# A change to a kernel

A Trainium2 kernel in Tile for eight cores. Each change is traced through the code before it is run; then its result is given, and at the end why.

## The inputs

From the reference program:

~~~python
D_MODEL = 1024
BATCH = 1
SEQ = 512
DEPTH = 2
GRID_W = 64
CTX_LEN = 256
Q_BLOCK = 128
ROPE_BASE = 10000.0
EPS = 1e-6
A_HEADS = 4
A_HD = 64
A_VD = 2 * A_HD
B_HEADS = 8
B_NOPE = 64
B_ROPE = 32
B_QK = B_NOPE + B_ROPE
B_VD = 64
B_QLORA = 384
B_KVLORA = 256
POOL_WINDOWS = (2, 4, 8, 16)
POOL_GROUP = 128
C_WIDTH = len(POOL_WINDOWS) * POOL_GROUP
D_WIDTH = 512
N_BRANCH = 4
BRANCH_W = 512
D_FF = 4 * D_MODEL
IN_SIZES = (2 * A_HEADS * A_HD, 2 * A_HEADS * A_HD, A_HEADS * A_VD,
            B_QLORA, B_KVLORA, B_ROPE,
            C_WIDTH,
            D_WIDTH, D_WIDTH, D_WIDTH,
            N_BRANCH * D_MODEL)
D_IN = sum(IN_SIZES)
kernel_name = 'hybrid_parallel_gated_diffusion_block'
_drawn_inputs = setup_float32
def setup_float32(seed: int = 0) -> dict:
    key = jax.random.key(0)
    ks = jax.random.split(key, 26)
    f32 = jnp.float32
    def nrm(k, shape, scale):
        return jax.random.normal(k, shape, f32) * scale
    def gain(k, shape, noise=0.05):
        return 1.0 + nrm(k, shape, noise)
    return {
        'x': nrm(ks[0], (BATCH, SEQ, D_MODEL), 1.0),
        'c': nrm(ks[1], (BATCH, D_MODEL), 1.0),
        'ctx': nrm(ks[2], (BATCH, CTX_LEN, D_MODEL), 1.0),
        'c_ctx': nrm(ks[3], (D_MODEL,), 1.0),
        'w_mod': nrm(ks[4], (DEPTH, D_MODEL, 6 * D_MODEL), D_MODEL ** -0.5),
        'b_mod': nrm(ks[5], (DEPTH, 6 * D_MODEL), 0.02),
        'g_norm1': gain(ks[6], (DEPTH, D_MODEL)),
        'g_norm2': gain(ks[7], (DEPTH, D_MODEL)),
        'w_in': nrm(ks[8], (DEPTH, D_MODEL, D_IN), D_MODEL ** -0.5),
        'gq_a': gain(ks[9], (DEPTH, A_HD)),
        'gk_a': gain(ks[10], (DEPTH, A_HD)),
        'lam_a': nrm(ks[11], (DEPTH, 4, A_HD), 0.1),
        'g_sub_a': gain(ks[12], (DEPTH, A_VD)),
        'g_cq': gain(ks[13], (DEPTH, B_QLORA)),
        'w_uq': nrm(ks[14], (DEPTH, B_QLORA, B_HEADS * B_QK), B_QLORA ** -0.5),
        'g_ckv': gain(ks[15], (DEPTH, B_KVLORA)),
        'w_ukv': nrm(ks[16], (DEPTH, B_KVLORA, B_HEADS * (B_NOPE + B_VD)), B_KVLORA ** -0.5),
        'gq_b': gain(ks[17], (DEPTH, B_QK)),
        'gk_b': gain(ks[18], (DEPTH, B_QK)),
        'w_pool': nrm(ks[19], (DEPTH, len(POOL_WINDOWS), POOL_GROUP, POOL_GROUP), POOL_GROUP ** -0.5),
        's_pool': gain(ks[20], (DEPTH, C_WIDTH), 0.1),
        'w_conv': nrm(ks[21], (DEPTH, 3, D_WIDTH), 3 ** -0.5),
        'w_branch': nrm(ks[22], (DEPTH, N_BRANCH, BRANCH_W, D_MODEL), BRANCH_W ** -0.5),
        'w_o': nrm(ks[23], (DEPTH, D_MODEL, D_MODEL), D_MODEL ** -0.5),
        'w_ff1': nrm(ks[24], (DEPTH, D_MODEL, D_FF), D_MODEL ** -0.5),
        'w_ff2': nrm(ks[25], (DEPTH, D_FF, D_MODEL), D_FF ** -0.5),
    }
def setup_float32(seed=0):
    import zlib
    import numpy as np
    out = dict(_drawn_inputs(seed))
    spreads = {}
    factors = {'gq_a': 8.0,
     'gk_a': 8.0,
     'lam_a': 3.855,
     'g_sub_a': 4.611,
     'g_cq': 8.0,
     'g_ckv': 8.0,
     'gq_b': 8.0,
     'gk_b': 8.0}
    for name, (base, spread) in spreads.items():
        noise = np.random.default_rng([zlib.crc32(name.encode()), seed]).standard_normal(out[name].shape)
        drawn = base * np.exp(spread * noise) if base else spread * noise
        out[name] = jnp.asarray(drawn.astype(out[name].dtype))
    for name, factor in factors.items():
        out[name] = (out[name] * factor).astype(out[name].dtype)
    return out
def setup_inputs():
    return {k: jnp.asarray(v).astype(jnp.bfloat16) for k, v in setup_float32(0).items()}
~~~

## The kernel

This version passes the check below. Parts that the changes do not touch are left out, as marked.

~~~python
import math
import numpy as np
import concourse.bass as bass
from concourse import mybir
from concourse.kernels.custom_comms import mesh
F32 = mybir.dt.float32
F16 = mybir.dt.float16
BF16 = mybir.dt.bfloat16
ACT = mybir.ActivationFunctionType
ALU = mybir.AluOpType
AX = mybir.AxisListType
G8 = [list(range(8))]
EPS = 1e-6
O_QA, O_KA, O_VA, O_CQ, O_CKV, O_KR, O_POOL, O_PB, O_PC, O_PX, O_G = (
# ... lines 15 to 70 left out
def kernel(tc, ins, outs):
    nc = tc.nc
    V, S, P, T = nc.vector, nc.scalar, nc.gpsimd, nc.tensor
# ... lines 74 to 79 left out
    with contextlib.ExitStack() as st:
        st.enter_context(tc.manual_schedule(engines={mybir.EngineType.SP, mybir.EngineType.Pool}))
# ... lines 82 to 90 left out
        def big(which=None):
            if which is None:
                which = order[0][turn[0] % len(order[0])]
                turn[0] += 1
            return pb.tile([128, 1024], F32, tag="p" + which, name="big")
        def tpt():
            return pt.tile([128, 1024], F16, tag="tp", name="tp")
        def tps():
            return pt.tile([128, 512], F32, tag="tp", name="tps")
        def kp(a):
            return a.rearrange("(k p) n -> p k n", p=128)
        def load_mod(l, W, eng, dep=None):
# ... lines 103 to 122 left out
        def load_qkv(l, W, eng, a, b, step=4):
# ... lines 124 to 139 left out
        def load_u(l, W, eng, dep=None):
# ... lines 141 to 185 left out
            w1 = ap.tile([128, 8, 512], BF16, tag="R13", name="wf1")
# ... lines 187 to 194 left out
        W, Wn = {}, {}
# ... lines 196 to 208 left out
        eps = cp.tile([128, 1], F32, name="eps")
# ... lines 210 to 222 left out
        def rstd_act(out, src, parts, g, scale, mid=None):
# ... lines 224 to 226 left out
        def mods_own(W):
            ps = tps()
            pv = ps[:, 0:24].rearrange("p (i c) -> p i c", i=6)
            for i in range(6):
                for k in range(8):
                    T.matmul(pv[:, i, :], lhsT=W["mod"][k // 4][:, k % 4, i * 128:(i + 1) * 128], rhs=cT[:, k, :], start=(k == 0), stop=(k == 7))
# ... lines 233 to 236 left out
            V.tensor_tensor(msum[:], mown[:], pvv[:, :, :, 1], ALU.add)
            V.tensor_tensor(mown[:], msum[:], W["bmod"][:].unsqueeze(2).to_broadcast([128, 6, 2]), ALU.add)
            return mown
        def mods_gather(l, W, mown):
            mg = ap.tile([128, 8, 12], F32, tag="mg%d" % l, name="mg")
            mesh.tile_mesh_allgather_device(tc, mg[:], mown[:].rearrange("p i b -> p (i b)"), "R p f -> S p R f", replica_groups=G8)
            mv = mg[:].rearrange("p r f -> p (r f)").rearrange("p (a k b) -> p a k b", a=6, b=2)
            AB = ap.tile([128, 2, 8, 2], F32, tag="AB%d" % l, name="AB")
            for z, i in ((0, 1), (1, 4)):
                tmp = sm.tile([128, 8, 2], F32, tag="ab_t", name="ab_t")
                V.tensor_scalar(tmp[:], mv[:, i], 1.0, None, ALU.add)
                V.tensor_tensor(AB[:, z], tmp[:], W["gn"][:, z, :].unsqueeze(2).to_broadcast([128, 8, 2]), ALU.mult)
            return mv, AB
        def gt_rep(mv, z):
# ... lines 251 to 253 left out
            P.tensor_scalar(rep[:, :, 0:64], mv[:, i, :, 0:1].to_broadcast([128, 8, 64]), sc, None, ALU.mult)
            P.tensor_scalar(rep[:, :, 64:96], mv[:, i, :, 1:2].to_broadcast([128, 8, 32]), sc, None, ALU.mult)
            return rep
        def gt_mm(rep, z, gt, tag):
            pg = big(tag)
            for k in range(8):
                T.matmul(pg[0:96, k * 128:(k + 1) * 128], lhsT=rep[:, k, :], rhs=ident[:], start=True, stop=True)
            S.copy(gt[:, z, 0:512], pg[0:96, 0:512])
            V.tensor_copy(gt[:, z, 512:1024], pg[0:96, 512:1024])
        def row_rstd(xh, nt):
# ... lines 264 to 266 left out
            for h, xp in enumerate(xh):
                w = xp.shape[-1]
                S.activation(scr[0:nt, o:o + w], xp, ACT.Square, scale=1024 ** -0.5, accum_out=ss[0:nt, h:h + 1])
                o += w
            sv = sm.tile([128, 1], F32, tag="ssv", name="ssv")
            if len(xh) == 2:
                V.tensor_tensor(sv[0:nt], ss[0:nt, 0:1], ss[0:nt, 1:2], ALU.add)
            else:
                V.tensor_scalar(sv[0:nt], ss[0:nt, 0:1], ss[0:nt, 1:2], ss[0:nt, 2:3], ALU.add, ALU.add)
# ... lines 276 to 278 left out
        def modulate16(xt, rstd, mv, AB, z, sh, nt, hT, hx=None, after=None):
            xn = t1_.tile([96, 1024], F16, tag="xn", name="xn")
            V.tensor_scalar(xn[0:nt, 0:512], xt[0:nt, 0:512], rstd, None, ALU.mult)
            S.activation(xn[0:nt, 512:1024], xt[0:nt, 512:1024], ACT.Copy, scale=rstd)
            tva = tpt()[:].rearrange("p (k c) -> p k c", k=8)
            tvb = tpt()[:].rearrange("p (k c) -> p k c", k=8)
            for k in range(8):
                tv = tva if k < 6 else tvb
                T.transpose(tv[:, k, 0:nt], xn[0:nt, k * 128:(k + 1) * 128], ident[0:nt, 0:nt])
            segs = [(0, 64, 0)] + ([(64, 96, 1)] if nt == 96 else [])
            for k in (6, 7):
                for a, b, c in segs:
                    S.activation(hT[:, k, a:b], tvb[:, k, a:b], ACT.Identity, scale=AB[:, z, k, c:c + 1], bias=mv[:, sh, k, c:c + 1])
            for g, k0, k1 in ((0, 0, 4), (1, 4, 6)):
                for a, b, c in segs:
# ... lines 294 to 296 left out
                    V.tensor_tensor(tw, tva[:, k0:k1, a:b], AB[:, z, k0:k1, c:c + 1].to_broadcast([128, k1 - k0, n]), ALU.mult)
                    V.tensor_tensor(hT[:, k0:k1, a:b], tw, mv[:, sh, k0:k1, c:c + 1].to_broadcast([128, k1 - k0, n]), ALU.add)
# ... lines 299 to 305 left out
        def gate_load(dst, dep):
            P.tensor_copy(dst, dep)
# ... lines 308 to 314 left out
        for l in range(2):
# ... lines 316 to 318 left out
            NT = 768 if L0 else 512
            ntile = 6 if L0 else 4
            nhl = 2 if L0 else 1
            mv, AB = mods[l]
            gb = W["gb"]
            ident96 = ident[0:96, 0:96]
# ... lines 325 to 327 left out
            if L0:
# ... lines 329 to 332 left out
                V.scalar_tensor_tensor(dlo[:], ident[0:96, 0:96], rs, dhi[:], ALU.mult, ALU.subtract)
                hLo = ap.tile([128, 8, 96], F16, tag="hLo", name="hLo")
                ph = big("C")
                pv = ph[:].rearrange("p (k c) -> p k c", k=8)
                for k in range(8):
                    T.matmul(pv[:, k, 0:96], lhsT=x0[:, k * 128:(k + 1) * 128], rhs=dhi[:], start=True, stop=False)
                    T.matmul(pv[:, k, 0:96], lhsT=x0[:, k * 128:(k + 1) * 128], rhs=dlo[:], start=False, stop=True)
                for k0 in (0, 4):
                    ks = slice(k0, k0 + 4)
                    t = tp_.tile([128, 4, 96], F32, tag="h0_t", name="h0_t")
                    for a, b, c in ((0, 64, 0), (64, 96, 1)):
                        n = b - a
                        V.tensor_tensor(t[:, :, a:b], pv[:, ks, a:b], AB[:, 0, ks, c:c + 1].to_broadcast([128, 4, n]), ALU.mult)
                        V.tensor_tensor(t[:, :, a:b], t[:, :, a:b], mv[:, 0, ks, c:c + 1].to_broadcast([128, 4, n]), ALU.add)
                    S.copy(hT[:, ks, :], t[:])
                    (P if k0 == 0 else V).tensor_tensor(hLo[:, ks, :], t[:], hT[:, ks, :], ALU.subtract)
                mesh.tile_mesh_allgather_device(tc, hg[:], hT[:].rearrange("p k c -> p (k c)"), "R p f -> S p R f", replica_groups=G8)
# ... lines 350 to 358 left out
            else:
# ... lines 360 to 362 left out
                mesh.tile_mesh_allgather_device(tc, hg[:], hx[:].rearrange("p k c -> p (k c)"), "R p f -> S p R f", replica_groups=G8)
# ... lines 364 to 367 left out
            P.tensor_tensor(C2[:], rope[:, 0:64].unsqueeze(1).to_broadcast([96, 2, 64]), gb2, ALU.mult)
            P.tensor_tensor(S2[:, :, 0:32], rope[:, 64:96].unsqueeze(1).to_broadcast([96, 2, 32]), gb2[:, :, 32:64], ALU.mult)
            P.tensor_tensor(S2[:, :, 32:64], rope[:, 96:128].unsqueeze(1).to_broadcast([96, 2, 32]), gb2[:, :, 0:32], ALU.mult)
            CB = ap.tile([96, 2, 32], F32, tag="CB", name="CB")
            SB = ap.tile([96, 2, 32], F32, tag="SB", name="SB")
            for z, o in ((0, 192), (1, 288)):
                P.tensor_tensor(CB[:, z], rope[:, 128:160], gb[:, o:o + 32], ALU.mult)
                P.tensor_tensor(SB[:, z, 0:16], rope[:, 160:176], gb[:, o + 16:o + 32], ALU.mult)
                P.tensor_tensor(SB[:, z, 16:32], rope[:, 176:192], gb[:, o:o + 16], ALU.mult)
            gnp = ap.tile([96, 64], F32, tag="gnp", name="gnp")
            P.tensor_tensor(gnp[:], gb[:, 128:192], gb[:, 224:288], ALU.mult)
            lp = ap.tile([128, 2, 64], F32, tag="lamp", name="lamp")
            ltv = W["lam"][:].rearrange("p (a b) -> p a b", a=4)
            P.tensor_tensor(lp[:], ltv[:, 0:4:2, :], ltv[:, 1:4:2, :], ALU.mult)
# ... lines 382 to 384 left out
            S.activation(le[:], ls[:], ACT.Exp)
            nlam = sm.tile([128, 1], F32, tag="nlam", name="nlam")
            V.tensor_tensor(nlam[:], le[:, 1:2], le[:, 0:1], ALU.subtract)
            V.tensor_scalar(nlam[:], nlam[:], -lam_init, None, ALU.add)
# ... lines 389 to 392 left out
            def own_proj(ps, a, b, lo):
                n = b - a
                for k in range(8):
                    T.matmul(ps[0:96, 0:n], lhsT=hT[:, k, :], rhs=wq[:, k, a:b], start=(k == 0), stop=(k == 7 and not lo))
                if lo:
                    for k in range(8):
                        T.matmul(ps[0:96, 0:n], lhsT=hLo[:, k, :], rhs=wq[:, k, a:b], start=False, stop=(k == 7))
            def colproj(ps, c0, c1, po=0):
                m = c1 - c0
                for k in range(8):
                    T.matmul(ps[po:po + m, 0:512], lhsT=w2[:, k, c0:c1], rhs=hgv[:, :, k, 0:64], start=(k == 0), stop=(k == 7))
                    if L0:
                        T.matmul(ps[po:po + m, 512:768], lhsT=w2[:, k, c0:c1], rhs=hgv[:, :, k, 64:96], start=(k == 0), stop=(k == 7))
            if L0:
                QA, KA, EA = 0, 96, 480
                QB, KB, EB = 0, 192, 576
            else:
                QA, KA, EA = 0, 32, 128
                QB, KB, EB = 0, 64, 256
            exsA = ap.tile([128, 8, EA], F16, tag="e1a", name="exsA")
            exsB = ap.tile([96, 8, EB], F16, tag="e1b", name="exsB")
            vs = ap.tile([96, 8, 256], F16, tag="vsh2", name="vs")
            vsv = vs[:].rearrange("p (h s) f -> p h s f", s=2)
            ptmp = ap.tile([96, 2048], F32, tag="e2b", name="ptmp")
            tt1, tt2 = ptmp[:, 0:1024], ptmp[:, 1024:2048]
            p1 = big("A")
            own_proj(p1[:, 0:512], O_CQ, O_CQ + 384, L0)
            own_proj(p1[:, 512:1024], O_CKV, O_CKV + 288, L0)
            p2 = big("B")
            own_proj(p2[:, 0:512], O_KA, O_KA + 512, L0)
            own_proj(p2[:, 512:1024], O_QA, O_QA + 512, L0)
            sqt = ap.tile([96, 1024], F32, tag="t6", name="sqt")
            ss3 = sm.tile([96, 3], F32, tag="ss3", name="ss3")
            for j, (a, b) in enumerate(((0, 384), (512, 768), (768, 800))):
                S.activation(sqt[:, a:b], p1[0:96, a:b], ACT.Square, scale=(b - a) ** -0.5, accum_out=ss3[:, j:j + 1])
            rs3 = sm.tile([96, 3], F32, tag="rs3", name="rs3")
            rstd_act(rs3[:], ss3[:], 96, 3, 1.0)
            lat16 = ap.tile([96, nhl, 640], F16, tag="mprod", name="lat16")
            if L0:
                latn = ap.tile([96, 640], F32, tag="qBg", name="latn")
                for (a, b, o, j) in ((0, 384, 0, 0), (512, 768, 384, 1)):
                    V.scalar_tensor_tensor(latn[:, o:o + b - a], p1[0:96, a:b], rs3[:, j:j + 1], gb[:, 320 + o:320 + o + b - a], ALU.mult, ALU.mult)
                    S.copy(lat16[:, 0, o:o + b - a], latn[:, o:o + b - a])
                    V.tensor_tensor(lat16[:, 1, o:o + b - a], latn[:, o:o + b - a], lat16[:, 0, o:o + b - a], ALU.subtract)
            else:
                for (a, b, o, j) in ((0, 384, 0, 0), (512, 768, 384, 1)):
                    V.scalar_tensor_tensor(lat16[:, 0, o:o + b - a], p1[0:96, a:b], rs3[:, j:j + 1], gb[:, 320 + o:320 + o + b - a], ALU.mult, ALU.mult)
            kB = ap.tile([96, 8, nhl, 96], F16, tag="kBms", name="kB")
            kr = sm.tile([96, 3, 32], F32, tag="kr", name="kr")
            V.scalar_tensor_tensor(kr[:, 0], p1[0:96, 768:800], rs3[:, 2:3], CB[:, 1], ALU.mult, ALU.mult)
            V.scalar_tensor_tensor(kr[:, 1, 0:16], p1[0:96, 784:800], rs3[:, 2:3], SB[:, 1, 0:16], ALU.mult, ALU.mult)
            V.scalar_tensor_tensor(kr[:, 1, 16:32], p1[0:96, 768:784], rs3[:, 2:3], SB[:, 1, 16:32], ALU.mult, ALU.mult)
            krt = sm.tile([96, 2, 32], F16, tag="krt", name="krt")
            P.tensor_tensor(kr[:, 2], kr[:, 0], kr[:, 1], ALU.add)
            P.tensor_copy(krt[:, 0], kr[:, 2])
            if L0:
# ... lines 449 to 456 stand in the diff
            p2v = p2[0:96, :].rearrange("p (z g d) -> p z g d", z=2, d=64)
            ssA16 = sm.tile([96, 16], F32, tag="ss16", name="ss16")
            V.reduce_sum(ssA16[:], sqt[:].rearrange("p (g d) -> p g d", d=64), AX.X)
            rsA16 = sm.tile([96, 16], F32, tag="rs16", name="rs16")
            rstd_act(rsA16[:], ssA16[:], 96, 16, 1.0 / 64)
            v1 = tt1.rearrange("p (z g d) -> p z g d", z=2, d=64)
            v2 = tt2.rearrange("p (z g d) -> p z g d", z=2, d=64)
# ... lines 464 to 566 stand in the diff
                r1 = tt2[:, 0:256].rearrange("p (h d) -> p h d", d=32)
                r2 = tt2[:, 256:512].rearrange("p (h d) -> p h d", d=32)
                for half in range(2):
                    src = pq[0:96, half * 512:half * 512 + 384].rearrange("p (g d) -> p g d", d=96)
                    hs = slice(half * 4, half * 4 + 4)
                    rb = rsB[:, half * 4:half * 4 + 4].unsqueeze(2).to_broadcast([96, 4, 64])
                    V.tensor_tensor(b1[:, hs] if L0 else qB[:, hs, 0, 0:64], src[:, :, 0:64], rb, ALU.mult)
                    if L0:
                        S.copy(qB[:, hs, 0, 0:64], b1[:, hs])
# ... lines 576 to 584 stand in the diff
                    V.tensor_tensor(r1, r1, r2, ALU.add)
# ... lines 586 to 606 stand in the diff
                    for j in range(4 * nhl):
                        T.transpose(tb[0:96, j * 96:(j + 1) * 96], kB[:, hp * 4 + j // nhl, j % nhl, :], ident96)
                    n = 2 * nhl * 96
                    src = tb[0:96, 0:2 * n].rearrange("p (j c) -> p j c", j=2)
                    dst = exsB[:, hp * 4:hp * 4 + 4, KB:KB + n].rearrange("p (j s) c -> p j s c", s=2)
# ... lines 612 to 617 stand in the diff
                        T.transpose(tb[0:96, j * 96:(j + 1) * 96], qB[:, hp * 4 + j // nhl, j % nhl, :], ident96)
                    src = tb[0:96, 0:4 * nhl * 96].rearrange("p (j a c) -> p j a c", j=2, a=2 * nhl)
                    dst = exsB[:, hp * 4:hp * 4 + 4, QB:QB + 2 * nhl * qb].rearrange("p (j s) (a c) -> p j s a c", s=2, c=qb)
                    for s_ in range(2):
                        cpy = V.tensor_copy if hp else S.copy
                        cpy(dst[:, :, s_, :, 0:32], src[:, :, :, 32 * s_:32 * s_ + 32])
                        if L0:
# ... lines 625 to 637 stand in the diff
                    last = t in (3, 5)
                    o = py[0:64, t * 128:(t + 1) * 128]
                    dia = 0 if first else (2 if last else 1)
                    T.matmul(o, lhsT=d16[:, t, :], rhs=band[:, dia, :], start=True, stop=False)
                    if not first:
# ... lines 643 to 652 stand in the diff
                cac2 = ap.tile([128, 768], F32, tag="macc", name="cac2")
                for a, b, o in segs:
                    n = b - a
                    V.tensor_scalar(cacc[64:128, a:b], uc[64:128, o:o + n], wcf[64:128, 1:2], None, ALU.mult)
                    V.scalar_tensor_tensor(cac2[64:128, a:b], uc[64:128, o - 1:o - 1 + n], wcf[64:128, 0:1], cacc[64:128, a:b], ALU.mult, ALU.add)
                    V.scalar_tensor_tensor(cacc[64:128, a:b], uc[64:128, o + 1:o + 1 + n], wcf[64:128, 2:3], cac2[64:128, a:b], ALU.mult, ALU.add)
                V.tensor_tensor(ycp[64:128, :], cacc[64:128, 0:NT], pbp[64:128, 0:NT], ALU.mult)
                nA = 384 if L0 else 256
                yg = ap.tile([128, 8 * (NT + 2 * nA)], F16, tag="R34", name="yg")
# ... lines 662 to 673 stand in the diff
            mesh.tile_mesh_allgather_device(tc, ygc, ycp[:], "R p f -> S p R f", replica_groups=G8)
            load_f1(l, W, nc.sync)
            load_wo(l, W, nc.sync)
            qBg = ap.tile([96, 2, nhl, nA], F16, tag="qBg", name="qBg")
            qAg = ap.tile([128, nhl, nA], F16, tag="qAg", name="qAg")
            for m in range(nhl):
                cpy = P.tensor_copy if m else V.tensor_copy
                cpy(qAg[:, m, 0:256].rearrange("p (r i) -> p r i", i=32), exA[:, :, QA + m * 48:QA + m * 48 + 32])
                if L0:
                    cpy(qAg[:, m, 256:384].rearrange("p (r i) -> p r i", i=16), exA[:, :, QA + m * 48 + 32:QA + m * 48 + 48])
            for hh in range(2):
                cpy = P.tensor_copy if hh else V.tensor_copy
                for z in range(nhl):
                    o = QB + (hh * nhl + z) * qb
                    cpy(qBg[:, hh, z, 0:256].rearrange("p (r i) -> p r i", i=32), exB[:, :, o:o + 32])
                    if L0:
                        cpy(qBg[:, hh, z, 256:384].rearrange("p (r i) -> p r i", i=16), exB[:, :, o + 32:o + 48])
            macc = ap.tile([128, 768], F16, tag="macc", name="macc")
            ms = ap.tile([128, 8, nt], F16, tag="kBms", name="ms")
            msx = [(0, 512, 0, 64)] + ([(512, 768, 64, 96)] if L0 else [])
            def merge(n, first, last, tag):
                box = {}
                mms = []
                for a, b, ta, tb_ in msx:
                    if n < 2:
                        ygn, wbn = (ygA, W["bA"]) if n == 0 else (ygB, W["bB"])
                        for h in range(4):
                            if a == 0:
                                rhs = ygn[:, 2 * h:2 * h + 2, 0:256].rearrange("p s (r i) -> p r s i", i=32)
                            else:
                                rhs = ygn[:, 2 * h:2 * h + 2, 256:384].rearrange("p s (r i) -> p r s i", i=16)
                            mms.append((a, b, wbn[:, h, :], rhs, h == 0, h == 3))
                    else:
                        rows = slice(0, 64) if n == 2 else slice(64, 128)
                        for r in range(8):
                            mms.append((a, b, W["bC"][rows, r, :], ygc[rows, r, a:b], r == 0, r == 7))
                def mm(part):
                    if "pp" not in box:
                        box["pp"] = big(tag)
                    for a, b, w, rhs, st_, sp_ in part:
                        T.matmul(box["pp"][:, a:b], lhsT=w, rhs=rhs, start=st_, stop=sp_)
                def tail():
                    pp = box["pp"]
                    if first:
                        V.scalar_tensor_tensor(macc[:, 0:NT], th[:, n, :], 1.0, pp[:, 0:NT], ALU.add, ALU.mult)
                        return
                    mprod = ap.tile([128, 768], F16, tag="mprod", name="mprod")
                    V.scalar_tensor_tensor(mprod[:, 0:NT], th[:, n, :], 1.0, pp[:, 0:NT], ALU.add, ALU.mult)
                    if not last:
                        V.tensor_tensor(macc[:, 0:NT], macc[:, 0:NT], mprod[:, 0:NT], ALU.add)
                        return
                    for a, b, ta, tb_ in msx:
                        w = tb_ - ta
                        V.tensor_tensor(ms[:, :, ta:tb_], macc[:, a:b].rearrange("p (r i) -> p r i", i=w), mprod[:, a:b].rearrange("p (r i) -> p r i", i=w), ALU.add)
                return [(lambda part=mms[i:i + 4]: mm(part)) for i in range(0, len(mms), 4)] + [tail]
            def max_exp(ps, nk, scale, pout):
# ... lines 730 to 732 left out
                V.tensor_scalar(nb[:], mx[:], -scale, None, ALU.mult)
                sden = sm.tile([128, 1], F32, tag="sden", name="sden")
                S.activation(pout[:, 0:nk], ps[:, 0:nk], ACT.Exp, scale=scale, bias=nb[:], accum_out=sden[:])
# ... lines 736 to 745 left out
            def ptrans(pairs, nkt, dsts):
                step = 3 if nkt == 6 else 2
                for g, t0 in enumerate(range(0, nkt, step)):
                    tpp = tps()
                    for t in range(step):
                        for i, (pe, dg) in enumerate(pairs):
                            T.matmul(tpp[:, t * 128:(t + 1) * 128], lhsT=pe[:, (t0 + t) * 128:(t0 + t + 1) * 128], rhs=dg[:], start=(i == 0), stop=(i == len(pairs) - 1))
                    src = tpp[:, 0:step * 128].rearrange("p (t q) -> p t q", t=step)
                    if g == 0:
                        S.copy(dsts(t0, step), src)
# ... lines 756 to 758 left out
            def scoreA(co, a, m):
                ps = big()
                qs = slice(256, 384) if co else slice(a * 128, a * 128 + 128)
                for c0, c1, ka, kb in SEG[co]:
                    if L0:
                        for z in range(2):
                            kz = KA + (m * 2 + z) * 96
                            T.matmul(ps[:, c0:c1], lhsT=qAg[:, m, qs], rhs=exA[:, :, kz + ka:kz + kb].rearrange("p r (t i) -> p t r i", i=16), start=(z == 0), stop=(z == 1))
                    else:
                        rows = slice(m * 64, m * 64 + 64)
                        T.matmul(ps[:, c0:c1], lhsT=qAg[rows, 0, qs],
                                 rhs=exA[rows, :, KA + ka:KA + kb].rearrange("p r (t i) -> p t r i", i=16), start=True, stop=True)
# ... lines 771 to 773 left out
            def scoreB(co, a, hh):
                ps = big()
                qs = slice(256, 384) if co else slice(a * 128, a * 128 + 128)
                pairs = ((0, 0), (0, 1), (1, 0)) if L0 else ((0, 0),)
                for c0, c1, ka, kb in SEG[co]:
                    for i, (zq, zk) in enumerate(pairs):
                        kz = KB + (hh * nhl + zk) * 96
                        T.matmul(ps[:, c0:c1], lhsT=qBg[:, hh, zq, qs], rhs=exB[:, :, kz + ka:kz + kb].rearrange("p r (t i) -> p t r i", i=16), start=(i == 0), stop=(i == len(pairs) - 1))
# ... lines 782 to 784 left out
            PTA = ap.tile([128, 6, 256], F16, tag="x1", name="PTA")
            PTAc = ap.tile([128, 2, 128], F16, tag="PTAc", name="PTAc")
            PTB = ap.tile([128, 2, 6, 256], F16, tag="PTB", name="PTB")
            PTBc = ap.tile([128, 2, 2, 128], F16, tag="qAx", name="PTBc")
            yB = ap.tile([128, nA], F16, tag="yB", name="yB")
            yA = ap.tile([128, nA], F16, tag="yA", name="yA")
            def pv(po, rows, cols, PTx, PTc):
                for t in range(6):
                    T.matmul(po[rows, 0:256], lhsT=vd[:, t, cols], rhs=PTx[:, t, :], start=(t == 0), stop=(t == 5))
                if L0:
                    for t in range(2):
                        T.matmul(po[rows, 256:384], lhsT=vd[:, 4 + t, cols], rhs=PTc[:, t, :], start=(t == 0), stop=(t == 1))
            eA = {}
            def endA1():
                po = tps()
# ... lines 800 to 803 left out
                S.copy(yAu[:, 0:nA], po[:, 0:nA])
                eA["po"] = yAu
                eA["sq"] = sqA
            def endA2():
                po = tps()
                T.matmul(po[:, 0:nA], lhsT=ones[:], rhs=eA["sq"][:, 0:nA], start=True, stop=True)
                rA = ap.tile([128, 2, 384], F32, tag="uc", name="rA")
                S.activation(rA[:, 0, 0:nA], po[:, 0:nA], ACT.Ln, scale=1.0 / 128, bias=eps[:])
                S.activation(rA[:, 1, 0:nA], rA[:, 0, 0:nA], ACT.Exp, scale=-0.5)
                eA["r"] = rA
            def endA3():
                V.scalar_tensor_tensor(yA[:], eA["po"][:, 0:nA], gsub[:], eA["r"][:, 1, 0:nA], ALU.mult, ALU.mult)
                mesh.tile_mesh_allgather_device(tc, ygA, yA[:], "R p f -> S p R f", replica_groups=G8)
            def endB(hh):
                po = tps()
                rows = slice(hh * 64, hh * 64 + 64)
                pv(po, rows, slice(128 + hh * 64, 192 + hh * 64), PTB[:, hh], PTBc[:, hh])
                S.copy(yB[rows, :], po[rows, 0:nA])
                if hh == 1:
                    mesh.tile_mesh_allgather_device(tc, ygB, yB[:], "R p f -> S p R f", replica_groups=G8)
            def dA(co, a):
                return (lambda t0, n: PTAc[:, t0:t0 + n]) if co else (lambda t0, n: PTA[:, t0:t0 + n, a * 128:(a + 1) * 128])
            def dB(co, a, hh):
                return (lambda t0, n: PTBc[:, hh, t0:t0 + n]) if co else (lambda t0, n: PTB[:, hh, t0:t0 + n, a * 128:(a + 1) * 128])
            cos = [(False, 0), (False, 1)] + ([(True, 0)] if L0 else [])
            tiles = [("A", co, a, m) for co, a in cos for m in range(2)] + [("B", co, a, hh) for hh in range(2) for co, a in cos]
# ... lines 830 to 832 left out
            def gt0():
                gt_mm(reps[0], 0, gt, "C")
                reps.append(gt_rep(mv, 1))
            fill = merge(2, True, False, "C") + merge(3, False, False, "C") + [gt0]
            fillA = merge(0, False, False, "C")
            nB = len([t for t in tiles if t[0] == "B"])
# ... lines 839 to 841 left out
            with tc.manual_schedule(engines={mybir.EngineType.PE, mybir.EngineType.Activation, mybir.EngineType.DVE, mybir.EngineType.Pool, mybir.EngineType.SP}):
                for i in range(n_t + 2):
                    if soon:
                        soon.pop(0)()
                    if i < n_t:
                        kind, co, a, x = tiles[i]
                        sc[i] = scoreA(co, a, x) if kind == "A" else scoreB(co, a, x)
                    if 1 <= i <= n_t:
                        kind, co, a, x = tiles[i - 1]
                        dgs[i - 1] = diag(sc[i - 1][1], x if kind == "A" else 0)
                    if i >= 2:
                        kind, co, a, x = tiles[i - 2]
                        nkt = 2 if co else 6
                        if kind == "A":
# ... lines 856 to 877 left out
                gt_mm(reps[1], 1, gt, "B")
                for f in merge(1, False, True, "A"):
                    f()
            mr = ap.tile([128, 8, nt], F16, tag="qBmr", name="mr")
            mesh.tile_mesh_alltoall_device(tc, mr[:], ms[:], "R p S f -> S p R f", replica_groups=G8)
# ... lines 883 to 888 left out
            x1 = ap.tile([96, 1024], F32, tag="x1", name="x1")
            xin = x0 if L0 else xres
            for half in range(2):
# ... lines 892 to 907 left out
            aT = ap.tile([128, 4, NT], F16, tag="t6", name="aT")
# ... lines 909 to 945 left out
                fr = ap.tile([nt, 8, w], F16, tag=("e2a", "e2b", "PTB")[ci], name="frt")
# ... lines 947 to 972 left out
                    ob = ap.tile([64, w], BF16, tag=("uc", "macc", "mprod")[ci], name="ob")
# ... lines 974 to 983 left out
~~~

## The check

Each version is built for the chip and then run in the instruction-level simulator with its race detector on. The run must end, and the outputs must be finite and agree with the reference within bounds. A version can fail by a data race, a semaphore race, a deadlock, NaN or inf, wrong values, a read of memory that it has not written, or a refusal by the build. The simulator fills memory that was never written with NaN and refuses most reads of bytes that still belong to an earlier tile. Tile gives a tile its slot at its first write; tiles of one tag take their slots in the order in which the code first writes them, while other ready work may be reordered; a deadlock over slots is found when the kernel is built. The race detector takes semaphore waits and drains, with what follows from them, as order. Queue order serves between TensorE's matmuls and transposes, except in the row-tile case below; on another engine it does not order a compute instruction's write after an earlier compute instruction's read, whatever the distance. It also counts as data races, when nothing orders them, two engines on one PSUM bank and 32-partition quadrant, reads included; two matmuls from different row tiles of one tiling mode into one bank and quadrant; and two Pool instructions in which different Q7 cores both read or both write the same 16 partitions, the cores being counted from each operand's start partition. A wait on an engine's compute instruction covers its earlier compute instructions. Most reads of SBUF or PSUM bytes last written under another tensor's name are refused, padding included.

## Change 1, to the kernel above

~~~diff
--- before.py
+++ after.py
@@ -449,8 +449,6 @@
                 P.tensor_tensor(krt[:, 1], kr[:, 2], krt[:, 0], ALU.subtract)
             for z in range(nhl):
                 P.tensor_copy(kB[:, :, z, 64:96], krt[:, z:z + 1, :].to_broadcast([96, 8, 32]))
-            pu = big("C")
-            colproj(pu, 0, 128)
             def sq_a():
                 S.activation(sqt[:], p2[0:96, :], ACT.Square)
             sq_a()
@@ -464,103 +462,116 @@
             V.tensor_tensor(v1, p2v, C2[:].unsqueeze(2).to_broadcast([96, 2, 8, 64]), ALU.mult)
             V.tensor_tensor(v2[:, :, :, 0:32], p2v[:, :, :, 32:64], S2[:, :, 0:32].unsqueeze(2).to_broadcast([96, 2, 8, 32]), ALU.mult)
             V.tensor_tensor(v2[:, :, :, 32:64], p2v[:, :, :, 0:32], S2[:, :, 32:64].unsqueeze(2).to_broadcast([96, 2, 8, 32]), ALU.mult)
-            latT = ap.tile([128, 5 * nhl, 96], F16, tag="latT", name="latT")
-            tl = tpt()
-            for z in range(nhl):
-                for i in range(5):
-                    j = z * 5 + i
-                    T.transpose(tl[:, j * 96:(j + 1) * 96], lat16[:, z, i * 128:(i + 1) * 128], ident96)
-            S.copy(latT[:], tl[:, 0:5 * nhl * 96].rearrange("p (j c) -> p j c", c=96))
-            p3 = tps()
-            own_proj(p3, O_VA, O_VA + 512, False)
-            pv3 = p3[0:96, 0:512].rearrange("p (h d) -> p h d", d=128)
-            pq = big("A")
-            for half in range(2):
+            with tc.manual_schedule(engines={mybir.EngineType.PE, mybir.EngineType.Activation, mybir.EngineType.DVE}):
+                latT = ap.tile([128, 5 * nhl, 96], F16, tag="latT", name="latT")
+                tl = tpt()
                 for z in range(nhl):
-                    for k in range(3):
-                        T.matmul(pq[0:96, half * 512:half * 512 + 384], lhsT=latT[:, z * 5 + k, :], rhs=W["uq"][:, k, half * 384:(half + 1) * 384],
-                                 start=(z == 0 and k == 0), stop=(z == nhl - 1 and k == 2))
-            u16 = ap.tile([128, NT], F16, tag="yB", name="u16")
-            S.copy(u16[:], pu[:, 0:NT])
-            S.copy(vsv[:, :, 0, 0:128], pv3)
-            P.tensor_copy(vsv[:, :, 1, 0:128], vsv[:, :, 0, 0:128])
-            rsb = rsA16[:].unsqueeze(2).to_broadcast([96, 16, 64])
-            w1_ = tt1.rearrange("p (g d) -> p g d", d=64)
-            w2_ = tt2.rearrange("p (g d) -> p g d", d=64)
-            V.tensor_tensor(tt1, tt1, tt2, ALU.add)
-            kqA = ap.tile([96, 2048 if L0 else 1024], F16, tag="x1", name="kqA")
-            if L0:
-                kA = kqA[:, 0:2048].rearrange("p (g z a d) -> p g z a d", g=8, z=2, a=2)
-                qA = ap.tile([96, 8, 2, 64], F16, tag="qAx", name="qAx")
-                V.tensor_tensor(w2_, w1_, rsb, ALU.mult)
-                kv_ = w2_[:, 0:8].unsqueeze(2).to_broadcast([96, 8, 2, 64])
-                S.copy(kA[:, :, 0], kv_)
-                S.copy(qA[:, :, 0], w2_[:, 8:16])
-                V.tensor_tensor(kA[:, :, 1], kv_, kA[:, :, 0], ALU.subtract)
-                V.tensor_tensor(qA[:, :, 1], w2_[:, 8:16], qA[:, :, 0], ALU.subtract)
-            else:
-                V.tensor_tensor(kqA[:].rearrange("p (g d) -> p g d", d=64), w1_, rsb, ALU.mult)
-            n = 384 if L0 else 96
-            for hp in range(2):
-                tk = tpt()
-                for hh in range(2):
-                    h = hp * 2 + hh
-                    if L0:
-                        for m in range(2):
-                            for z in range(2):
-                                j = hh * 384 + (m * 2 + z) * 96
-                                T.transpose(tk[:, j:j + 96], kA[:, 2 * h + m, z].rearrange("p a d -> p (a d)"), ident96)
-                    else:
-                        T.transpose(tk[:, hh * 96:hh * 96 + 96], kqA[:, h * 128:(h + 1) * 128], ident96)
-                for hh in range(2):
-                    h = hp * 2 + hh
-                    dst, sr = exsA[:, 2 * h:2 * h + 2, KA:KA + n], tk[:, hh * n:(hh + 1) * n].unsqueeze(1).to_broadcast([128, 2, n])
-                    if hp:
-                        V.tensor_copy(dst, sr)
-                    else:
-                        S.copy(dst, sr)
-            tq = tpt()
-            if L0:
-                for g in range(8):
-                    T.transpose(tq[:, g * 96:(g + 1) * 96], qA[:, g].rearrange("p a d -> p (a d)"), ident96)
-                tqv = tq[:, 0:768].rearrange("p (h m c) -> p h m c", h=4, m=2)
-                for m in range(2):
-                    qd = exsA[:, :, QA + 48 * m:QA + 48 * m + 48].rearrange("p (h s) c -> p h s c", s=2)
-                    S.copy(qd[:, :, :, 0:32], tqv[:, :, m, 0:64].rearrange("p h (s c) -> p h s c", s=2))
-                    S.copy(qd[:, :, :, 32:48], tqv[:, :, m, 64:96].rearrange("p h (s c) -> p h s c", s=2))
-            else:
-                for h in range(4):
-                    T.transpose(tq[:, h * 96:(h + 1) * 96], kqA[:, 512 + h * 128:512 + (h + 1) * 128], ident96)
-                tqv = tq[:, 0:384].rearrange("p (h c) -> p h c", h=4)[:, :, 0:64].rearrange("p h (s c) -> p h s c", s=2)
-                V.tensor_copy(exsA[:, :, QA:QA + 32].rearrange("p (h s) c -> p h s c", s=2), tqv)
-            exA = ap.tile([128, 8, EA], F16, tag="e2a", name="exA")
-            mesh.tile_mesh_alltoall_device(tc, exA[:], exsA[:], "R p S f -> S p R f", replica_groups=G8)
-            pk = big("B")
-            ukv = W["ukv"][:].rearrange("p k (h d) -> p k h d", d=128)
-            for z in range(nhl):
+                    for i in range(5):
+                        j = z * 5 + i
+                        T.transpose(tl[:, j * 96:(j + 1) * 96], lat16[:, z, i * 128:(i + 1) * 128], ident96)
+                S.copy(latT[:], tl[:, 0:5 * nhl * 96].rearrange("p (j c) -> p j c", c=96))
+                p3 = tps()
+                own_proj(p3, O_VA, O_VA + 512, False)
+                pv3 = p3[0:96, 0:512].rearrange("p (h d) -> p h d", d=128)
+                pq = big("A")
+                for half in range(2):
+                    for z in range(nhl):
+                        for k in range(3):
+                            T.matmul(pq[0:96, half * 512:half * 512 + 384], lhsT=latT[:, z * 5 + k, :], rhs=W["uq"][:, k, half * 384:(half + 1) * 384],
+                                     start=(z == 0 and k == 0), stop=(z == nhl - 1 and k == 2))
+                S.copy(vsv[:, :, 0, 0:128], pv3)
+                P.tensor_copy(vsv[:, :, 1, 0:128], vsv[:, :, 0, 0:128])
+                pk = big("B")
+                ukv = W["ukv"][:].rearrange("p k (h d) -> p k h d", d=128)
+                for z in range(nhl):
+                    for k in range(2):
+                        T.matmul(pk[0:96, 0:512], lhsT=latT[:, z * 5 + 3 + k, :], rhs=ukv[:, k, :, 0:64], start=(z == 0 and k == 0), stop=(z == nhl - 1 and k == 1))
                 for k in range(2):
-                    T.matmul(pk[0:96, 0:512], lhsT=latT[:, z * 5 + 3 + k, :], rhs=ukv[:, k, :, 0:64], start=(z == 0 and k == 0), stop=(z == nhl - 1 and k == 1))
-            for k in range(2):
-                T.matmul(pk[0:96, 512:1024], lhsT=latT[:, 3 + k, :], rhs=ukv[:, k, :, 64:128], start=(k == 0), stop=(k == 1))
-            pc_ = big("C")
-            colproj(pc_, 128, 256)
-            with tc.manual_schedule(engines={mybir.EngineType.Activation, mybir.EngineType.DVE}):
+                    T.matmul(pk[0:96, 512:1024], lhsT=latT[:, 3 + k, :], rhs=ukv[:, k, :, 64:128], start=(k == 0), stop=(k == 1))
+                pu = big("C")
+                colproj(pu, 0, 128)
+                rsb = rsA16[:].unsqueeze(2).to_broadcast([96, 16, 64])
+                w1_ = tt1.rearrange("p (g d) -> p g d", d=64)
+                w2_ = tt2.rearrange("p (g d) -> p g d", d=64)
+                V.tensor_tensor(tt1, tt1, tt2, ALU.add)
+                kqA = ap.tile([96, 2048 if L0 else 1024], F16, tag="x1", name="kqA")
+                if L0:
+                    kA = kqA[:, 0:2048].rearrange("p (g z a d) -> p g z a d", g=8, z=2, a=2)
+                    qA = ap.tile([96, 8, 2, 64], F16, tag="qAx", name="qAx")
+                    V.tensor_tensor(w2_, w1_, rsb, ALU.mult)
+                    kv_ = w2_[:, 0:8].unsqueeze(2).to_broadcast([96, 8, 2, 64])
+                    S.copy(kA[:, :, 0], kv_)
+                    S.copy(qA[:, :, 0], w2_[:, 8:16])
+                else:
+                    V.tensor_tensor(kqA[:].rearrange("p (g d) -> p g d", d=64), w1_, rsb, ALU.mult)
                 pqv = pq[0:96, :].rearrange("p (z c) -> p z c", z=2)[:, :, 0:384]
                 sqq = ap.tile([96, 1280], F32, tag="t6", name="sqq")
                 S.activation(sqq[:, 0:768].rearrange("p (z c) -> p z c", z=2), pqv, ACT.Square)
                 S.activation(sqq[:, 768:1280], pk[0:96, 0:512], ACT.Square)
-                S.copy(vsv[:, :, 0, 128:256], pk[0:96, 512:1024].rearrange("p (h d) -> p h d", d=128))
-                P.tensor_copy(vsv[:, :, 1, 128:256], vsv[:, :, 0, 128:256])
                 ssB = sm.tile([96, 24], F32, tag="ssB", name="ssB")
                 sqh = sqq[:, 0:768].rearrange("p (h d) -> p h d", d=96)
+                if L0:
+                    V.tensor_tensor(kA[:, :, 1], kv_, kA[:, :, 0], ALU.subtract)
+                    V.tensor_tensor(qA[:, :, 1], w2_[:, 8:16], qA[:, :, 0], ALU.subtract)
                 V.reduce_sum(ssB[:, 0:8], sqh[:, :, 0:64], AX.X)
                 V.reduce_sum(ssB[:, 16:24], sqh[:, :, 64:96], AX.X)
                 V.reduce_sum(ssB[:, 8:16], sqq[:, 768:1280].rearrange("p (h d) -> p h d", d=64), AX.X)
+                u16 = ap.tile([128, NT], F16, tag="yB", name="u16")
+                S.copy(u16[:], pu[:, 0:NT])
+                S.copy(vsv[:, :, 0, 128:256], pk[0:96, 512:1024].rearrange("p (h d) -> p h d", d=128))
+                P.tensor_copy(vsv[:, :, 1, 128:256], vsv[:, :, 0, 128:256])
                 rsB = sm.tile([96, 24], F32, tag="rsB", name="rsB")
                 lnB = sm.tile([96, 24], F32, tag="lnB", name="lnB")
-                S.activation(lnB[:, 0:16], ssB[:, 0:16], ACT.Ln, scale=1.0 / 64, bias=eps[0:96])
-                S.activation(lnB[:, 16:24], ssB[:, 16:24], ACT.Ln, scale=1.0 / 32, bias=eps[0:96])
-                S.activation(rsB[:], lnB[:], ACT.Exp, scale=-0.5)
+                def rstdB():
+                    S.activation(lnB[:, 0:16], ssB[:, 0:16], ACT.Ln, scale=1.0 / 64, bias=eps[0:96])
+                    S.activation(lnB[:, 16:24], ssB[:, 16:24], ACT.Ln, scale=1.0 / 32, bias=eps[0:96])
+                    S.activation(rsB[:], lnB[:], ACT.Exp, scale=-0.5)
+                if not L0:
+                    rstdB()
+                n = 384 if L0 else 96
+                for hp in range(2):
+                    tk = tpt()
+                    for hh in range(2):
+                        h = hp * 2 + hh
+                        if L0:
+                            for m in range(2):
+                                for z in range(2):
+                                    j = hh * 384 + (m * 2 + z) * 96
+                                    T.transpose(tk[:, j:j + 96], kA[:, 2 * h + m, z].rearrange("p a d -> p (a d)"), ident96)
+                        else:
+                            T.transpose(tk[:, hh * 96:hh * 96 + 96], kqA[:, h * 128:(h + 1) * 128], ident96)
+                    for hh in range(2):
+                        h = hp * 2 + hh
+                        dst, sr = exsA[:, 2 * h:2 * h + 2, KA:KA + n], tk[:, hh * n:(hh + 1) * n].unsqueeze(1).to_broadcast([128, 2, n])
+                        if hp:
+                            V.tensor_copy(dst, sr)
+                        else:
+                            S.copy(dst, sr)
+                    if L0 and hp == 0:
+                        rstdB()
+                tq = tpt()
+                if L0:
+                    for g in range(8):
+                        T.transpose(tq[:, g * 96:(g + 1) * 96], qA[:, g].rearrange("p a d -> p (a d)"), ident96)
+                    tqv = tq[:, 0:768].rearrange("p (h m c) -> p h m c", h=4, m=2)
+                    for m in range(2):
+                        qd = exsA[:, :, QA + 48 * m:QA + 48 * m + 48].rearrange("p (h s) c -> p h s c", s=2)
+                        S.copy(qd[:, :, :, 0:32], tqv[:, :, m, 0:64].rearrange("p h (s c) -> p h s c", s=2))
+                        S.copy(qd[:, :, :, 32:48], tqv[:, :, m, 64:96].rearrange("p h (s c) -> p h s c", s=2))
+                else:
+                    for h in range(4):
+                        T.transpose(tq[:, h * 96:(h + 1) * 96], kqA[:, 512 + h * 128:512 + (h + 1) * 128], ident96)
+                    tqv = tq[:, 0:384].rearrange("p (h c) -> p h c", h=4)[:, :, 0:64].rearrange("p h (s c) -> p h s c", s=2)
+                    V.tensor_copy(exsA[:, :, QA:QA + 32].rearrange("p (h s) c -> p h s c", s=2), tqv)
+                exA = ap.tile([128, 8, EA], F16, tag="e2a", name="exA")
+                mesh.tile_mesh_alltoall_device(tc, exA[:], exsA[:], "R p S f -> S p R f", replica_groups=G8)
+                vd = ap.tile([128, 6, 256], F16, tag="vd", name="vd")
+                mesh.tile_mesh_alltoall_device(tc, vd[:], vs[:], "R (t p) S f -> S (R p) t f", sizes={"p": 16, "t": 6}, replica_groups=G8)
+                pc_ = big("C")
+                colproj(pc_, 128, 256)
+                pd = tps()
+                for t in range(ntile):
+                    T.matmul(pd[:, t * 64:(t + 1) * 64], lhsT=u16[:, t * 128:(t + 1) * 128], rhs=W["pool"][:], start=True, stop=True)
                 qB = ap.tile([96, 8, nhl, 96], F16, tag="qBmr", name="qB")
                 b1 = tt1[:, 0:512].rearrange("p (h d) -> p h d", d=64)
                 b2 = tt1[:, 512:1024].rearrange("p (h d) -> p h d", d=64)
@@ -576,9 +587,16 @@
                     V.tensor_tensor(r1[:, hs], src[:, :, 64:96], CB[:, 0:1].to_broadcast([96, 4, 32]), ALU.mult)
                     V.tensor_tensor(r2[:, hs, 0:16], src[:, :, 80:96], SB[:, 0:1, 0:16].to_broadcast([96, 4, 16]), ALU.mult)
                     V.tensor_tensor(r2[:, hs, 16:32], src[:, :, 64:80], SB[:, 0:1, 16:32].to_broadcast([96, 4, 16]), ALU.mult)
+                pcs = ap.tile([128, 768], F32, tag="macc", name="pcs")
+                S.copy(pcs[64:128, 0:NT], pc_[0:64, 0:NT])
                 V.tensor_tensor(b2, pk[0:96, 0:512].rearrange("p (g d) -> p g d", d=64), rsB[:, 8:16].unsqueeze(2).to_broadcast([96, 8, 64]), ALU.mult)
                 rrb = rsB[:, 16:24].unsqueeze(2).to_broadcast([96, 8, 32])
                 gnb = gnp[:].unsqueeze(1).to_broadcast([96, 8, 64])
+                pbp = big("A")
+                colproj(pbp, 256, 320, 64)
+                uc = ap.tile([128, 774], F32, tag="uc", name="uc")
+                P.memset(uc[64:128, :], 0.0)
+                segs = [(0, 512, 1)] + ([(512, 768, 515)] if L0 else [])
                 if L0:
                     V.tensor_tensor(b2, b2, gnb, ALU.mult)
                     S.copy(kB[:, :, 0, 0:64], b2)
@@ -586,21 +604,18 @@
                     V.tensor_tensor(r2, r1, rrb, ALU.mult)
                     V.tensor_tensor(kB[:, :, 1, 0:64], b2, kB[:, :, 0, 0:64], ALU.subtract)
                     S.copy(qB[:, :, 0, 64:96], r2)
-                    V.tensor_tensor(qB[:, :, 1, 0:64], b1, qB[:, :, 0, 0:64], ALU.subtract)
-                    V.tensor_tensor(qB[:, :, 1, 64:96], r2, qB[:, :, 0, 64:96], ALU.subtract)
                 else:
                     V.tensor_tensor(kB[:, :, 0, 0:64], b2, gnb, ALU.mult)
                     V.tensor_tensor(r1, r1, r2, ALU.add)
                     V.tensor_tensor(qB[:, :, 0, 64:96], r1, rrb, ALU.mult)
-                pd = tps()
-                for t in range(ntile):
-                    T.matmul(pd[:, t * 64:(t + 1) * 64], lhsT=u16[:, t * 128:(t + 1) * 128], rhs=W["pool"][:], start=True, stop=True)
+                for a, b, o in segs:
+                    V.tensor_tensor(uc[64:128, o:o + b - a], pcs[64:128, a:b], pc_[64:128, a:b], ALU.mult)
+                if L0:
+                    V.tensor_tensor(qB[:, :, 1, 0:64], b1, qB[:, :, 0, 0:64], ALU.subtract)
+                    V.tensor_tensor(qB[:, :, 1, 64:96], r2, qB[:, :, 0, 64:96], ALU.subtract)
                 d16 = ap.tile([128, ntile, 64], F16, tag="d16", name="d16")
                 S.copy(d16[:], pd[:, 0:ntile * 64].rearrange("p (t c) -> p t c", c=64))
-                vd = ap.tile([128, 6, 256], F16, tag="vd", name="vd")
-                mesh.tile_mesh_alltoall_device(tc, vd[:], vs[:], "R (t p) S f -> S (R p) t f", sizes={"p": 16, "t": 6}, replica_groups=G8)
-                pcs = ap.tile([128, 768], F32, tag="macc", name="pcs")
-                S.copy(pcs[64:128, 0:NT], pc_[0:64, 0:NT])
+                S.preload_act_table_set("exp_and_others")
                 qb = 48 if L0 else 32
                 for hp in range(2):
                     tb = tpt()
@@ -612,6 +627,12 @@
                     cpy = V.tensor_copy if hp else S.copy
                     cpy(dst[:, :, 0], src)
                     cpy(dst[:, :, 1], src)
+                th = ap.tile([128, 4, NT], F16, tag="t6", name="th")
+                def gate(n, tag):
+                    pg = big(tag)
+                    colproj(pg, 320 + 128 * n, 448 + 128 * n)
+                    return lambda: S.activation(th[:, n, :], pg[:, 0:NT], ACT.Tanh, scale=0.5)
+                g2 = gate(2, "C")
                 for hp in range(2):
                     tb = tpt()
                     for j in range(4 * nhl):
@@ -625,13 +646,7 @@
                             cpy(dst[:, :, s_, :, 32:48], src[:, :, :, 64 + 16 * s_:80 + 16 * s_])
                 exB = ap.tile([96, 8, EB], F16, tag="e2b", name="exB")
                 mesh.tile_mesh_alltoall_device(tc, exB[:], exsB[:], "R p S f -> S p R f", replica_groups=G8)
-                uc = ap.tile([128, 774], F32, tag="uc", name="uc")
-                V.memset(uc[64:128, :], 0.0)
-                segs = [(0, 512, 1)] + ([(512, 768, 515)] if L0 else [])
-                for a, b, o in segs:
-                    V.tensor_tensor(uc[64:128, o:o + b - a], pcs[64:128, a:b], pc_[64:128, a:b], ALU.mult)
-                pbp = big("A")
-                colproj(pbp, 256, 320, 64)
+                g2()
                 py = big("B")
                 for t in range(ntile):
                     first = t in (0, 4)
@@ -643,10 +658,12 @@
                         T.matmul(o, lhsT=d16[:, t - 1, :], rhs=band[:, 3, :], start=False, stop=last)
                     if not last:
                         T.matmul(o, lhsT=d16[:, t + 1, :], rhs=band[:, 4, :], start=False, stop=True)
+                g3 = gate(3, "C")
                 ycp = ap.tile([128, NT], F16, tag="ycp", name="ycp")
                 spf = sm.tile([64, 1], F32, tag="spf", name="spf")
                 V.tensor_copy(spf[:], W["spool"][:])
                 S.activation(ycp[0:64, :], py[0:64, 0:NT], ACT.Copy, scale=spf[:])
+                g3()
                 wcf = sm.tile([128, 3], F32, tag="wcf", name="wcf")
                 V.tensor_copy(wcf[64:128], W["conv"][64:128])
                 cacc = ap.tile([128, 768], F32, tag="mprod", name="cacc")
@@ -662,12 +679,9 @@
                 ygc = yg[:, 0:8 * NT].rearrange("p (r f) -> p r f", r=8)
                 ygA = yg[:, 8 * NT:8 * (NT + nA)].rearrange("p (r f) -> p r f", r=8)
                 ygB = yg[:, 8 * (NT + nA):8 * (NT + 2 * nA)].rearrange("p (r f) -> p r f", r=8)
+                gate(0, "B")()
+                gate(1, "C")()
                 load_f2(l, W, nc.sync)
-                th = ap.tile([128, 4, NT], F16, tag="t6", name="th")
-                for n, tag in ((2, "C"), (3, "B"), (0, "C"), (1, "C")):
-                    pg = big(tag)
-                    colproj(pg, 320 + 128 * n, 448 + 128 * n)
-                    S.activation(th[:, n, :], pg[:, 0:NT], ACT.Tanh, scale=0.5)
             tc.keep_in_program_order(S.preload_act_table_set("natural_log_exp_and_others"))
             turn[0] = 0
             order[0] = "AB"
~~~

### Trace

1. Hunks in order.
   - a: drops `pu = big("C")` and its `colproj` before `sq_a`.
   - b: widens the manual region to PE, Activation and DVE. It moves `pk`, `pu`, `sqq`, `u16`, `rstdB`, `vd`, `pc_` and `pd` (tags pB, pC, tp, t6, yB, vd).
   - c: moves `pcs` (macc), `pbp` (pA) and `uc` up, and turns the `uc` memset from `V` into `P`.
   - d: the `uc` product now precedes the `qB` low-part subtractions; a table preload of `exp_and_others` is added.
   - e: `th` (t6) and `gate(2,"C")` go between the `kB` and `qB` transposes; the tanh is returned as a lambda.
   - f: `g2()` follows the exB exchange; `pbp` and `uc` leave their old place.
   - g: `g3` goes after `py`, on pC.
   - h: gates 0 and 1 go on pB and pC before `load_f2`.

2. pA, assuming one slot. Order: `p1`, `pq`, `pbp`. Does `pbp`'s matmul wait on anything behind it on PE? The last readers of `pq` are the Square into `sqq` and the DVE loop through `src[:, :, 64:80]`. These need `rsB` and `CB`. `rsB` needs `ssB`, which needs `pq` and `pk`, both earlier on PE. No edge returns to `pbp`. Closed.

3. pB. Order: `p2`, `pk`, `py`, gate 0.
   - `pk` waits for `sq_a` and the `v1`/`v2` reads, all printed earlier.
   - `py` waits for the Square of `pk[0:96, 0:512]`, the copy of columns 512:1024 and DVE's `b2`, all earlier in program order.
   - Gate 0 waits for `ycp[0:64, :]` on ScalarE, which precedes its tanh and needs only `py` and `spf`. Closed.

4. pC. Order: `pu`, `pc_`, gates 2, 3, 1.
   - `pc_` needs `S.copy(u16[:], pu[:, 0:NT])`. On ScalarE this follows the `kA` copies and the squares. None waits for a transpose of `tk`, and PE has issued `pk` and `pu` before `tk`.
   - Gate 2 needs the `pcs` copy and the `uc` product. Both precede the `kB` exchange copies in their queues, and their inputs precede gate 2 on PE.
   - Gate 3's matmuls need `g2()`'s tanh. It stands before them in the code, behind `tb` copies whose transposes are earlier on PE.
   - Gate 1 needs `g3()`, printed before it. Closed.

5. Tag tp, assuming two slots. First writes: `tl`, `p3`, `tk0`, `tk1`, `tq`, `pd`, then four `tb`.
   - `tk0` needs the `latT` copy; `tk1` needs the first `vsv` copy.
   - `tq` needs ScalarE's hp 0 copies; `pd` needs DVE's hp 1 copies.
   - The first `tb` needs `tq`'s readers, the second needs `S.copy(d16[:], ...)`. That copy sits before every `tb` copy on ScalarE.
   - The third `tb` needs the first one's ScalarE copies, the fourth the second's DVE copies. `gate(2,"C")` between them is already satisfied. No cycle.

6. ScalarE against DVE for L0. ScalarE: `kA` high, `qA` high, squares, `u16`, `vsv`, hp 0 copies, `rstdB`, `tq` copies. DVE: `w2_`, `kA` low, `qA` low, `ssB` sums, hp 1 copy.
   - Could ScalarE's hp 0 copy and DVE's `ssB` wait on each other? `ssB` needs the squares, which precede the hp 0 copy. hp 0 needs `kA` low, which precedes `ssB`.
   - In the second layer `rstdB` comes before `tk0` and needs only `ssB`. Closed.

7. Tag t6: `sqt`, `sqq`, `th`, later `aT`. `th` is first written by `g2()`. The readers of `sqq` are the three `reduce_sum` lines, long before. Each of the four `th[:, n, :]` is written once, n = 2, 3, 0, 1, before the merges. Does the lambda capture the wrong `pg` or `n`? Both are locals of each `gate` call, so no late binding.

8. macc, mprod and uc. `pcs` writes rows 64:128 and is read there by the `uc` product; `cac2` takes the slot later. `uc` rows 64:128 are zeroed over all 774 columns. Columns 1:513 and 515:771 are then written for L0. The stencil reads o-1 = 0 up to 771, all written. `segs` is defined before both uses. Closed.

9. Values of `qB` low. `V.tensor_tensor(qB[:, :, 1, 0:64], b1, ...)` moved past the `uc` product, which touches neither `tt1` nor `tt2`. Line 585, left out in part, stands before it as before. `kv_` and `w2_` alias `tt2`; `kA` low reads them before `r1` and `r2` overwrite, in DVE order with Tile's dependencies. `exB` shares tag e2b with `ptmp` and is taken after these reads.

10. Operand rules. The `uc` product has one PSUM input, `pc_`, and one SBUF input, `pcs`; the Trainium skill's PSUM page allows VectorE at most one tensor from PSUM. `P.memset(uc[64:128, :], 0.0)` targets SBUF, so the GpSimd ban on PSUM is not met. No PSUM tile grows. Do two engines meet on one bank of `pc_`? ScalarE reads rows 0:64 into `pcs` and DVE reads rows 64:128 with `pcs` as input, so DVE follows.

11. The new Pool memset starts at partition 64, so cores counted from its start are 0 to 3 on partitions 64:128. An earlier `P.tensor_copy(vsv[:, :, 1, 128:256], ...)` starts at 0, with cores 4 and 5 on 64:96. Is it ordered before the memset? The `vd` exchange reads `vs` between them. If Pool issues that exchange, it waits for the copy's completion first, and that orders the memset. The GpSimd page says consecutive Pool instructions are no barrier between cores, so queue order alone would not serve. The issuing engine of `mesh` is not printed.

12. After the memset, the next printed Pool writer over these partitions is `qAg` with m = 1 in L0. The `uc` product waits for the memset. DVE's later `exsB` copies follow it, and the exB exchange waits on them. If Pool issues exB, that wait precedes `qAg` and orders the memset before it. For `qBg` the arrival of exB gives the order either way. The open point is again only the issuing engine.

13. Activation tables: Ln and Exp in `rstdB` come before the `exp_and_others` preload. Only Copy and Tanh follow, and the ScalarE page lists tanh in that set. `natural_log_exp_and_others` is loaded after the gates. Closed.

14. Collectives: the order exA, vd, exB is unchanged. `vs` is complete before vd, since both halves and both Pool duplicates are printed above it. `load_f2` after the gates adds no wait to PE; its body is left out. W tiles and `hgv` were read by `colproj` before too.

15. Weighing: no slot cycle, unwritten read or changed value was found. The riskiest new access is `P.memset(uc[64:128, :], 0.0)`. It closes through the vd exchange before it and the exB exchange after it, if Pool issues those. A data race there is the main remaining doubt, ahead of a slot deadlock. The forecast is a pass.

Verdict before the run: it passes the check (chance of passing: 68 in 100).

### Result

The version passed the check.

## Why change 1 passed

A near version deadlocked:

~~~text
concourse.bass_interp.DeadlockException: Deadlock detected!
Tile wf1_846 (needed by I-847, InstDMACopy from kernel.py::188) is waiting for a slot of tag 'R13' of pool 'a' (bufs=1); all of that tag's slots are held by wph2_303.
Tile big_695 (needed by I-696, InstMatmult from kernel.py::403) is waiting for a slot of tag 'pC' of pool 'pbig' (bufs=1); all of that tag's slots are held by big_602.
Tile big_882 (needed by I-883, InstMatmult from kernel.py::785) is waiting for a slot of tag 'pA' of pool 'pbig' (bufs=1); all of that tag's slots are held by big_640.
If the tiles on a line above must be live at the same time, raise bufs= for their tag or give some of them another tag.
[cut]
~~~

From that version to this one:

~~~diff
--- before.py
+++ after.py
@@ -647,9 +647,4 @@
                 exB = ap.tile([96, 8, EB], F16, tag="e2b", name="exB")
                 mesh.tile_mesh_alltoall_device(tc, exB[:], exsB[:], "R p S f -> S p R f", replica_groups=G8)
-                uc = ap.tile([128, 774], F32, tag="uc", name="uc")
-                V.memset(uc[64:128, :], 0.0)
-                segs = [(0, 512, 1)] + ([(512, 768, 515)] if L0 else [])
-                for a, b, o in segs:
-                    V.tensor_tensor(uc[64:128, o:o + b - a], pcs[64:128, a:b], pc_[64:128, a:b], ALU.mult)
                 g2()
                 py = big("B")
~~~

The tightest place is tag pC, whose pool the message gives as bufs=1. `g2 = gate(2, "C")` puts its `colproj` on PE between the `kB` and the `qB` transposes. In the manual region PE keeps that order, so every reader of `pc_` must be able to finish without a later `qB` transpose.

They can. `S.copy(pcs[64:128, 0:NT], pc_[0:64, 0:NT])` and the early product into `uc` are the only readers of `pc_`. They stand before all the `tb` copies on ScalarE and DVE, and their matmuls precede gate 2 on PE.

The near version had the `uc` product again after the exB exchange. That second read of `pc_` stood on DVE behind the hp 1 `qB` copies. Those copies need transposes queued on PE behind gate 2, and gate 2 needed the slot that the late read still held. The message fits: tile big_695, needed by a matmul at line 403 in `colproj`, waits for pC held by big_602. Tiles and instructions share one count, and counting through the first layer's code from `pc_` as 602 gives 640 for `pbp` and 695 for gate 2. The pA wait is downstream, since the stalled DVE never reaches the `pbp` read into `ycp`. The R13 wait is likely downstream too: wph2_303 is, by its name, the `w2` that the stalled gates still have to read.

The rule is Tile's: a slot is freed only after every access of its tile. The check states that a deadlock over slots is found at build. Removing the late block cuts the cycle.

On a chip. No chip run of this version is shown, and a pass in the simulator leaves that open.

The trace in hindsight. Step 4 decided it: it says of the `pcs` copy and the `uc` product that "Both precede the kB exchange copies in their queues", which is what the near version breaks.

Two steps hold false words, without effect on the outcome. Step 2: "These need `rsB` and `CB`"; the Square of `pq` needs neither, and feeds `rsB` through `ssB`. Step 9: "Line 585, left out in part"; it is printed whole, `V.tensor_tensor(r1, r1, r2, ALU.add)`.

Step 15 ranked the Pool memset above the slot risk; the near run points to the slot. Steps 11 and 12 rested on the unprinted issuer of the exchanges, and step 14 on the left-out body of `load_f2`. The pass shows that the detector reported no race there, without showing which wait ordered the memset.

To carry over. When a matmul that refills a one-slot PSUM tag moves earlier on a manually ordered PE queue, check that every reader of the old tile, on every engine, precedes any instruction that needs a later PE result. A copy of the old reader left behind such an instruction on an engine that is also manually ordered closes the cycle.
